# A change to a kernel

A Trainium2 kernel in raw Bass for eight cores. Each change is traced through the code before it is run; then its result is given, and at the end why.

## The inputs

From the reference program:

~~~python
D_MODEL = 1024
BATCH = 16
SEQ = 2048
DEPTH = 2
EPS = 1e-6
POOL_WINDOWS = (2, 4, 8, 16)
POOL_GROUPS = 4
POOL_DH = D_MODEL // 8
POOL_WIDTH = POOL_GROUPS * POOL_DH
CONV_WIDTH = D_MODEL // 2
CONV_K = 3
AB_IN = POOL_WIDTH + 3 * CONV_WIDTH
AB_OUT = POOL_WIDTH + CONV_WIDTH
SGU_CHUNK = 128
SGU_GROUPS = 4
SGU_DH = D_MODEL // 8
SGU_WIDTH = SGU_GROUPS * SGU_DH
SB_HEADS = 8
SB_DH = 64
SB_WIDTH = SB_HEADS * SB_DH
SB_BLOCK = 128
CD_IN = 2 * SGU_WIDTH + 3 * SB_WIDTH
CD_OUT = SGU_WIDTH + SB_WIDTH
D_FF = 4 * D_MODEL
N_AB = (DEPTH + 1) // 2
N_CD = DEPTH // 2
kernel_name = 'hybrid_pool_conv_sgu_stickbreak_trunk'
def setup_inputs(seed: int = 0) -> dict:
    key = jax.random.key(seed)
    ks = jax.random.split(key, 20)
    nrm = jax.random.normal
    f32 = jnp.float32
    res_scale = 1.0 / math.sqrt(2 * DEPTH)
    return {
        'x': nrm(ks[0], (BATCH, SEQ, D_MODEL), f32),
        'mix_norm_g': 1.0 + 0.01 * nrm(ks[1], (DEPTH, D_MODEL), f32),
        'mlp_norm_g': 1.0 + 0.01 * nrm(ks[2], (DEPTH, D_MODEL), f32),
        'ab_w_in': nrm(ks[3], (N_AB, D_MODEL, AB_IN), f32) * D_MODEL ** -0.5,
        'pool_w': nrm(ks[4], (N_AB, POOL_GROUPS, POOL_DH, POOL_DH), f32) * POOL_DH ** -0.5,
        'pool_scale': 1.0 + 0.02 * nrm(ks[5], (N_AB, POOL_GROUPS, POOL_DH), f32),
        'conv_w': nrm(ks[6], (N_AB, CONV_K, CONV_WIDTH), f32) * CONV_K ** -0.5,
        'conv_b': 0.01 * nrm(ks[7], (N_AB, CONV_WIDTH), f32),
        'ab_w_out': nrm(ks[8], (N_AB, AB_OUT, D_MODEL), f32) * AB_OUT ** -0.5 * res_scale,
        'cd_w_in': nrm(ks[9], (N_CD, D_MODEL, CD_IN), f32) * D_MODEL ** -0.5,
        'sgu_norm_g': 1.0 + 0.01 * nrm(ks[10], (N_CD, SGU_WIDTH), f32),
        'sgu_norm_b': 0.01 * nrm(ks[11], (N_CD, SGU_WIDTH), f32),
        'sgu_w': nrm(ks[12], (N_CD, SGU_GROUPS, SGU_CHUNK, SGU_CHUNK), f32) * SGU_CHUNK ** -0.5,
        'sgu_b': 1.0 + 0.01 * nrm(ks[13], (N_CD, SGU_GROUPS, SGU_CHUNK), f32),
        'cd_w_out': nrm(ks[14], (N_CD, CD_OUT, D_MODEL), f32) * CD_OUT ** -0.5 * res_scale,
        'mlp_w1': nrm(ks[15], (DEPTH, D_MODEL, D_FF), f32) * D_MODEL ** -0.5,
        'mlp_w2': nrm(ks[16], (DEPTH, D_FF, D_MODEL), f32) * D_FF ** -0.5 * res_scale,
        'final_norm_g': 1.0 + 0.01 * nrm(ks[17], (D_MODEL,), f32),
    }
~~~

## The kernel

This version passes the check below. Parts that the changes do not touch are left out, as marked.

~~~python
import contextlib
import numpy as np
import concourse.bass as bass
import concourse.mybir as mybir
from concourse.bass_utils import run_bass_kernel_spmd
F32 = mybir.dt.float32
BF16 = mybir.dt.bfloat16
AF = mybir.ActivationFunctionType
ALU = mybir.AluOpType
NCORES = 8
SEQ = 2048
D = 1024
NSEQ = 2
EPS = 1e-6
NEG = -30000.0
ENGS = ("pe", "act", "dve", "pool", "sp")
# ... lines 17 to 51 left out
    def __init__(self):
        self.w = None
        self.rs = []
class Op:
    __slots__ = ("eng", "fn", "deps", "dma", "dur", "lat", "nbytes", "idx", "late", "start", "end",
                 "sig", "chan", "val", "val2", "vc", "waits", "succ", "npend", "ready", "aset", "boost")
SEMLAT = 0.12
# ... lines 59 to 66 stand in the diff
    def alias(self, new, old):
        pend = []
        for t in old:
            if t.w is not None:
                pend.append(t.w)
            pend.extend(t.rs)
        pend = list(dict.fromkeys(pend))
        for t in new:
            t.rs = t.rs + pend
    def op(self, eng, fn, rd=(), wr=(), dur=0.1, dma=None, nbytes=0, lat=0.0, aset=None, boost=0.0):
        o = Op()
        o.boost = boost
        o.eng = eng
        o.fn = fn
        o.dma = dma
        o.dur = dur
        o.lat = lat
        o.nbytes = nbytes
        o.aset = aset
        o.idx = len(self.ops)
        o.sig = dma is not None
        deps = {}
        for t in rd:
            if t.w is not None:
                deps[t.w] = 1
        for t in wr:
            if t.w is not None:
                deps[t.w] = 1
            for r in t.rs:
                deps[r] = 1
        o.deps = list(deps)
        for t in rd:
            t.rs.append(o)
        for t in wr:
            t.w = o
            t.rs = []
        self.ops.append(o)
        return o
    def order(self):
# ... lines 106 to 120 left out
        for o in reversed(ops):
            extra = o.dur if o.eng == "pe" else o.dur * STRETCH + SLACK
            if o.dma is not None:
                extra += DMA_FIX + 2.0 * o.nbytes / 1e6 / DMA_RATE
            extra += o.lat
# ... lines 126 to 141 left out
        while len(out) < n:
            best = None
            for e in ENGS:
# ... lines 145 to 148 left out
                else:
                    continue
                if best is None or s < best[0]:
# ... lines 152 to 160 left out
            if o.aset is not None and o.aset != aset:
                if aset is not None:
                    d += 1.4
                aset = o.aset
            free[e] = s + d
            end = s + d
            if o.dma is not None:
                dma_free = max(dma_free, s + d + 0.5) + o.nbytes / 1e6 / DMA_RATE
                end = dma_free + DMA_FIX
            end += o.lat
            o.end = end
# ... lines 172 to 177 stand in the diff
                    x.ready = r
                x.npend -= 1
                if x.npend == 0:
                    heap_push(ready[x.eng], (x.ready, x.idx))
        self.seq = out
        return out
    def place_waits(self):
# ... lines 185 to 187 left out
        by = {e: [] for e in ENGS}
        for o in self.seq:
            if o.dma is not None:
                g = gen.get(o.dma, 0) + 1
                gen[o.dma] = g
                o.chan = ("dma", o.dma)
# ... lines 194 to 201 left out
            for d in sorted(o.deps, key=lambda d: -d.end):
                if o.eng == "pe" and d.eng == "pe" and d.dma is None:
                    continue
                if c.get(d.chan, -1) >= d.val:
                    continue
# ... lines 207 to 212 left out
            o.waits = list(best.values())
# ... lines 214 to 216 left out
        self.by = by
        self.dma_keys = list(gen)
        for e in ENGS:
            k = 0
            for o in by[e]:
                if o.dma is None and o.sig:
                    k += 1
                    o.val2 = k
    def prepare(self, nc, st, finals):
        esem = {e: st.enter_context(nc.semaphore("s_" + e)) for e in ENGS}
        dsem = {k: st.enter_context(nc.semaphore("d_%d" % i)) for i, k in enumerate(self.dma_keys)}
        def semval(d):
            if d.dma is not None:
                return dsem[d.dma], 16 * d.val
            return esem[d.eng], d.val2
        def run(name, eng):
            for o in self.by[name]:
# ... lines 234 to 237 left out
                if o.dma is not None:
                    ins.then_inc(dsem[o.dma], 16)
                elif o.sig:
                    ins.then_inc(esem[name], 1)
        def wait_for(eng, d):
            s, v = semval(d)
            eng.wait_ge(s, v)
# ... lines 245 to 251 left out
class GOp:
    __slots__ = ("eng", "fn", "waits", "dma", "chan", "val", "sig", "vc", "idx", "val2")
class GSched:
# ... lines 255 to 259 left out
    def alias(self, new_lts, old_lts):
        pend = []
        for t in old_lts:
            if t.w is not None:
                pend.append(t.w)
            pend.extend(t.rs)
        for t in new_lts:
            t.rs = list(t.rs) + pend
    def op(self, eng, fn, reads=(), writes=(), dma_key=None):
        o = GOp()
        o.eng = eng
        o.fn = fn
        o.dma = dma_key is not None
        o.sig = o.dma
        o.idx = len(self.ops[eng])
        deps = []
        for t in reads:
            if t.w is not None:
                deps.append(t.w)
        for t in writes:
            if t.w is not None:
# ... lines 281 to 283 left out
        waits = []
        for d in deps:
            if (not d.dma) and (not o.dma) and d.eng == "pe" and eng == "pe":
                continue
            if cur.get(d.chan, -1) >= d.val:
                continue
# ... lines 290 to 298 left out
        o.waits = list(best.values())
        if o.dma:
            g = self.dma_gen.get(dma_key, 0) + 1
            self.dma_gen[dma_key] = g
            o.chan = ("dma", dma_key)
# ... lines 304 to 357 left out
def _prep_weights(inp):
# ... lines 359 to 401 left out
    cf = np.concatenate([
        gv, rc.reshape(128, 64),
        np.tile(inp["sgu_norm_g"][0].reshape(1, 512), (128, 1)),
        np.tile(inp["sgu_norm_b"][0].reshape(1, 512), (128, 1)),
        np.tile(inp["sgu_b"][0].reshape(1, 512), (128, 1)),
        np.full((128, 512), -0.5, np.float32),
# ... lines 408 to 419 left out
    sg = np.concatenate([wT, tril], axis=1).astype(np.float32)
    return dict(wblk=wblk, wmov=wmov, cf=cf, cb=cb, sg=sg)
def _prep_new(inp):
    def col(v, n):
        return v.reshape(n, 128).T
    cf = np.zeros((128, 144), np.float32)
# ... lines 426 to 437 left out
    bsb = np.ascontiguousarray(np.broadcast_to(inp["sgu_b"][0].reshape(1, 512), (128, 512))).astype(np.float32)
# ... lines 439 to 445 left out
class GeneralBuilder:
# ... lines 447 to 449 left out
        self.S = GSched(nc)
        self.xT, self.wblk, self.wmov, self.cf_d, self.cb_d, self.sg_d, self.oT = dram
# ... lines 452 to 457 left out
        self.blk_use = 0
        self.bank_rr = 0
    def sb(self, name, shape, dt, off=None):
# ... lines 461 to 463 left out
        nbytes = n * (4 if dt == F32 else 2)
        nbytes = (nbytes + 31) // 32 * 32
# ... lines 466 to 475 left out
        self.xn, _ = self.sb("xn", [128, 8, SEQ], BF16)
        self.mix, _ = self.sb("mix", [128, 8, SEQ], BF16)
        self.wring, _ = self.sb("wring", [128, GRING, 1024], BF16)
        self.cf, _ = self.sb("cfs", [128, 2176], F32)
        self.cb, _ = self.sb("cbs", [128, 1152], BF16)
        self.wmt, _ = self.sb("wmt", [128, 512], BF16)
        self.ms, _ = self.sb("ms", [128, 2, 512], F32)
# ... lines 483 to 519 left out
        self.sgst, o = self.sb("sgst", [128, 1024], F32, off=o)
# ... lines 521 to 577 left out
        self.S.alias([t for t in cur if t not in keep], old)
# ... lines 579 to 623 left out
        S = self.S
# ... lines 625 to 631 left out
    def load_x(self, s):
        for t in range(4):
            for c in range(8):
                ts = slice(t * 512, (t + 1) * 512)
                self.S.op("sp", (lambda c, ts: (lambda e: e.dma_start(
                    out=self.hT[:, c, ts], in_=self.xT[s, c * 128:(c + 1) * 128, ts])))(c, ts),
                          writes=[self.L_h[c][t]], dma_key=("h", c, t))
    def rmsnorm(self, gcol, final_seq=None):
        S = self.S
        hT, ms, cf = self.hT, self.ms, self.cf
# ... lines 642 to 647 left out
        for t in range(4):
# ... lines 649 to 655 left out
            S.op("act", (lambda bi, m: (lambda e: e.activation(out=ms[:, m, :], in_=self.bank_ap(bi), func=AF.Ln,
                                                               scale=1.0 / D, bias=cf[:, 60:61])))(bi, m),
                 reads=[self.L_bank[bi], self.L_cf], writes=[self.L_ms[m]])
            S.op("act", (lambda m: (lambda e: e.activation(out=ms[:, m, :], in_=ms[:, m, :], func=AF.Exp,
                                                           scale=-0.5)))(m),
# ... lines 661 to 687 left out
        S = self.S
# ... lines 689 to 709 left out
    def layer0(self):
        S = self.S
        cf = self.cf
# ... lines 713 to 735 left out
        for i in range(4):
# ... lines 737 to 772 left out
            while d < wdw:
                dst = (PX1, PX2)[k % 2]
# ... lines 775 to 797 left out
    def layer1(self):
        S = self.S
        cf = self.cf
# ... lines 801 to 812 left out
        bsb = cf[:, 1152:1664]
# ... lines 814 to 938 left out
    def att_item(self, a, ln, h, Tq, b, zi, avb):
        S = self.S
# ... lines 941 to 981 left out
        def st2():
            rd = L_q + L_k + [self.L_cb, L_Lp] + ([] if first else [L_Cs])
            S.op("pe", lambda pe: zmm(pe, True), reads=rd, writes=L_z)
# ... lines 985 to 1004 left out
    def build(self, st):
        self.blk_total = self.nseq * NBLK
        self.setup()
        for s in range(self.nseq):
            assert self.blk_use == s * NBLK
            self.load_x(s)
# ... lines 1011 to 1013 left out
        return self.S.prepare(st, final_waits=self.out_ops)
class Builder:
    def __init__(self, wseq=None):
        nc = self.nc = bass.Bass("TRN2", target_bir_lowering=False)
        self.S = Sched()
# ... lines 1019 to 1021 left out
        self.cf_d = nc.dram_tensor("cf", [128, 2176], F32, kind="ExternalInput").ap()
        self.cb_d = nc.dram_tensor("cb", [128, 1152], F32, kind="ExternalInput").ap()
        self.sg_d = nc.dram_tensor("sg", [128, 1024], F32, kind="ExternalInput").ap()
        self.ncf_d = nc.dram_tensor("ncf", [128, 144], F32, kind="ExternalInput").ap()
        self.bsb_d = nc.dram_tensor("bsb", [128, 512], F32, kind="ExternalInput").ap()
        self.ncb_d = nc.dram_tensor("ncb", [128, 1408], F32, kind="ExternalInput").ap()
        self.oT = nc.dram_tensor("oT", [NSEQ, D, SEQ], F32, kind="ExternalOutput").ap()
# ... lines 1029 to 1031 left out
        self.recording = wseq is None
        self.wseq = [] if wseq is None else wseq
        self.blk_next = 0
        self.blk_use = 0
        self.blk_free = 0
        self.rr = {}
        self.finals = []
        self.alloc()
    def sb(self, name, shape, dt, at=None):
# ... lines 1041 to 1043 left out
        nbytes = (n * (2 if dt == BF16 else 4) + 31) // 32 * 32
        if at is None:
            at = self.off
            self.off += nbytes
            assert self.off <= self.lim, (name, self.off)
        return self.nc.alloc_sbuf_tensor_at(name, list(shape), dt, offset=at), at, at + nbytes
    def alloc(self):
        nc = self.nc
        new = self.sb
        self.h = [new("h%d" % s, [128, 2, 8, 512], F32)[0] for s in range(2)]
        xn = [new("xn%d" % s, [128, 2, 8, 512], BF16) for s in range(2)]
        self.xn = [x[0] for x in xn]
        hid = [new("hid%d" % i, [128, 2, 8, 512], BF16) for i in range(2)]
        self.hid = [x[0] for x in hid]
        mx = [new("mix%d" % i, [128, 2, 8, 512], BF16) for i in range(2)]
        self.mx = [x[0] for x in mx]
        self.ring = new("ring", [128, RING, 1024], BF16)[0]
        self.Kh = [new("Kh%d" % s, [128, 4, 256], BF16)[0] for s in range(2)]
        self.Vh = [new("Vh%d" % s, [128, 2, 512], BF16)[0] for s in range(2)]
        self.cf = new("cfs", [128, 144], F32)[0]
        self.R = new("R", [128, 4, 128], F32)[0]
        self.cb = new("cbs", [128, 1408], BF16)[0]
# ... lines 1066 to 1072 stand in the diff
        self.prh = [new("prh%d" % s, [128, 4, 2], F32)[0] for s in range(2)]
        self.pah = [new("pah%d" % s, [128, 4, 16], F32)[0] for s in range(2)]
        self.AT = [new("AT%d" % i, [128, 6, 128], BF16)[0] for i in range(NAT)]
        self.st6 = new("st6", [128, 8, 8], F32)[0]
        at = mx[1][1]
        self.K, _, at = new("K", [128, 4, 1024], BF16, at=at)
        self.V, _, at = new("V", [128, 8, 512], BF16, at=at)
        at = hid[0][1]
        self.XB, _, at = new("XB", [128, 1024], F32, at=at)
        self.PR, _, at = new("PR", [128, 1026], F32, at=at)
        self.Y, _, at = new("Y", [128, 1024], F32, at=at)
        self.PA, _, at = new("PA", [128, 1040], F32, at=at)
        self.X1, _, at = new("X1", [128, 1040], F32, at=at)
        self.X2, _, at = new("X2", [128, 1040], F32, at=at)
# ... lines 1087 to 1093 stand in the diff
        self.stg = [[], []]
        for s in range(2):
            at = xn[s][1]
            for j in range(2):
                self.keep[s][j], _, at = new("keep%d%d" % (s, j), [128, 768], F32, at=at)
                self.C[s][j], _, at = new("C%d%d" % (s, j), [128, 768], F32, at=at)
                self.A[s][j], _, at = new("A%d%d" % (s, j), [128, 768], BF16, at=at)
            assert at <= xn[s][2]
            for j in range(8):
                self.stg[s].append(new("stg%d%d" % (s, j), [128, 512], F32, at=xn[s][1] + j * 2048)[0])
        self.t_h = [[[T() for c in range(8)] for t in range(2)] for s in range(2)]
        self.t_xn = [[[T() for c in range(8)] for t in range(2)] for s in range(2)]
        self.t_hid = [[[T() for c in range(8)] for t in range(2)] for i in range(2)]
        self.t_mx = [[[T() for c in range(8)] for t in range(2)] for i in range(2)]
# ... lines 1108 to 1110 left out
        self.t_cf, self.t_R, self.t_cb, self.t_wmt, self.t_fl, self.t_sg, self.t_ones = T(), T(), T(), T(), T(), T(), T()
        self.t_ms = [T(), T()]
# ... lines 1113 to 1127 left out
    def mx_all(self, i):
        return [x for t in self.t_mx[i] for x in t]
# ... lines 1130 to 1133 left out
    def kv_all(self):
        return [x for a in self.t_K for x in a] + self.t_V
    def att_all(self):
        return self.t_keep + self.t_C + self.t_A
    def bank(self, kind):
        l = BANKS[kind]
        i = self.rr.get(kind, 0)
        self.rr[kind] = i + 1
        return l[i % len(l)]
# ... lines 1143 to 1149 stand in the diff
            src = self.wblk[b] if kind == 0 else self.wmov[b][:, j * 1024:(j + 1) * 1024]
            self.S.op("pool", (lambda slot, src: (lambda e: e.dma_start(out=self.ring[:, slot, :], in_=src)))(slot, src),
                      rd=gate, wr=[self.t_ring[slot]], dur=0.55, dma=("ring", slot), nbytes=230000)
            self.blk_next += 1
    def take(self, key):
        if self.recording:
            self.wseq.append(key)
        self.prefetch()
        assert self.wseq[self.blk_use] == key
        slot = self.blk_use % RING
        self.blk_use += 1
        return slot
    def release(self):
        self.blk_free = self.blk_use
        self.prefetch()
    def mms(self, out, pairs, rd, wr, dur, skip=False):
# ... lines 1166 to 1172 left out
        return self.S.op("pe", fn, rd=rd, wr=wr, dur=dur)
    def acc(self, out, l, r, start, stop, rd, wr, dur=0.22):
        return self.S.op("pe", lambda e: e.matmul(out, lhsT=l, rhs=r, start=start, stop=stop), rd=rd, wr=wr, dur=dur)
    def act(self, out, in_, func, rd, wr, n, aset=None, **kw):
        return self.S.op("act", lambda e: e.activation(out=out, in_=in_, func=func, **kw), rd=rd, wr=wr,
                         dur=0.17 + n * 0.00083, aset=aset)
    def tt(self, eng, out, a, b, op, rd, wr, dur):
        return self.S.op(eng, lambda e: e.tensor_tensor(out=out, in0=a, in1=b, op=op), rd=rd, wr=wr, dur=dur)
    def stt(self, out, a, sc, b, op0, op1, rd, wr, dur=0.8, eng="dve"):
        return self.S.op(eng, lambda e: e.scalar_tensor_tensor(out=out, in0=a, scalar=sc, in1=b, op0=op0, op1=op1),
                         rd=rd, wr=wr, dur=dur)
    def ts(self, eng, out, a, s1, s2, op0, op1, rd, wr, dur):
        kw = {} if op1 is None else {"op1": op1}
        return self.S.op(eng, lambda e: e.tensor_scalar(out=out, in0=a, scalar1=s1, scalar2=s2, op0=op0, **kw),
                         rd=rd, wr=wr, dur=dur)
    def cp(self, eng, out, a, rd, wr, dur):
        return self.S.op(eng, lambda e: e.tensor_copy(out=out, in_=a), rd=rd, wr=wr, dur=dur)
    def proj(self, key, src, t_src, evac, tiles=(0, 1), fine=False):
        slot = self.take(key)
        tr = self.t_ring[slot]
        for t in tiles:
            bi = self.bank("g")
            if fine:
# ... lines 1196 to 1199 left out
                continue
            pairs = [(self.ring[:, slot, k * 128:(k + 1) * 128], src[:, t, k, :]) for k in range(8)]
            self.mms(self.bap(bi), pairs, [tr] + list(t_src[t]), [self.t_bank[bi]], MM8)
            evac(t, bi)
        self.release()
    def setup(self):
        S = self.S
# ... lines 1207 to 1237 stand in the diff
        steps = []
        def squares(q):
            def f():
                r = range(q * 4, q * 4 + 4)
                self.act(xn[:, t, q * 4:q * 4 + 4, :], h[:, t, q * 4:q * 4 + 4, :], AF.Square,
                         [th[c] for c in r], [tx[c] for c in r], 2048)
            return f
        st = {}
        def sums():
            self.tt("dve", xn[:, t, 0:4, :], xn[:, t, 0:4, :], xn[:, t, 4:8, :], ALU.add, tx, tx[0:4], 1.22)
            self.tt("dve", xn[:, t, 0:2, :], xn[:, t, 0:2, :], xn[:, t, 2:4, :], ALU.add, tx[0:4], tx[0:2], 0.69)
            self.tt("dve", xn[:, t, 0, :], xn[:, t, 0, :], xn[:, t, 1, :], ALU.add, tx[0:2], tx[0:1], 0.43)
        def rstd():
            bi = self.bank("n")
            if fine:
                for c in range(8):
                    self.acc(self.bap(bi), self.ones[:], xn[:, t, c, :], c == 0, c == 7, [tx[c], self.t_ones], [self.t_bank[bi]])
            else:
                self.mms(self.bap(bi), [(self.ones[:], xn[:, t, 0, :])], [tx[0], self.t_ones], [self.t_bank[bi]], 0.3)
            m = self.rr.get("ms", 0) % 2
            self.rr["ms"] = m + 1
            st["m"] = m
            self.act(self.ms[m][:], self.bap(bi), AF.Ln, [self.t_bank[bi], self.t_cf], [self.t_ms[m]], 512, aset="ln",
                     scale=1.0 / D, bias=self.cf[:, 60:61])
            self.act(self.ms[m][:], self.ms[m][:], AF.Exp, [self.t_ms[m]], [self.t_ms[m]], 512, aset="ln", scale=-0.5)
        def apply(c0, c1):
            def f():
                m = st["m"]
                for c in range(c0, c1):
                    g = self.cf[:, gcol + c:gcol + c + 1]
                    if final is None:
                        self.stt(xn[:, t, c, :], h[:, t, c, :], g, self.ms[m][:], ALU.mult, ALU.mult,
                                 [th[c], self.t_ms[m], self.t_cf], [tx[c]])
# ... lines 1271 to 1276 stand in the diff
                        self.finals.append(S.op("sp", (lambda dst, j: (lambda e: e.dma_start(out=dst, in_=self.stg[s][j][:])))(dst, j),
# ... lines 1278 to 1284 stand in the diff
    def norm(self, s, gcol, final=None):
        return self.norm_tile(s, 0, gcol, final) + self.norm_tile(s, 1, gcol, final)
    def layer0_in(self, s, p, m, tiles=(0, 1), first=True, last=True):
        S = self.S
        mx, tm = self.mx[m], self.t_mx[m]
        xn, tx = self.xn[s], self.t_xn[s]
        cf = self.cf
        XB, PR, Y, PA, X1, X2, pb = self.XB, self.PR, self.Y, self.PA, self.X1, self.X2, self.pb
        t0 = tiles[0]
        W = 512 * len(tiles)
        fw = W / 1024.0
        fresh = p == 0 and t0 == 0
        more = p == 0 or tiles[-1] == 0
        def begin():
# ... lines 1299 to 1305 stand in the diff
                    bi = self.bank("pool")
                    c = (t - t0) * 512
                    self.mms(self.bap(bi), [(self.cb[:, 128 + g * 128:256 + g * 128], pb[:, c:c + 512])],
                             [self.t_cb, self.t_pb], [self.t_bank[bi]], 0.25)
                    self.act(mx[:, t, g, :], self.bap(bi), AF.Copy, [self.t_bank[bi], self.t_cf], [tm[t][g]], 512,
                             scale=cf[:, 40 + g:41 + g])
            return f
        def xb_step(i):
            def f():
                if i == 0:
                    begin()
                def ev(t, bi):
                    c = (t - t0) * 512
                    self.act(XB[:, c:c + 512], self.bap(bi), AF.Copy, [self.t_bank[bi]], [self.t_XB[t - t0]], 512)
                self.proj((0, 4 * i, 0), xn, tx, ev, tiles, fine=fresh and i == 0)
            return f
        def gc_step(i):
            def f():
                if fresh:
                    S.op("pool", lambda e: e.memset(PR[:, 0:2], 0.0), wr=[self.t_PR], dur=0.1)
                else:
                    self.cp("pool", PR[:, 0:2], self.prh[s][:, i, :], [self.t_prh[s][i]], [self.t_PR], 0.3)
                def ev(t, bi):
                    c = (t - t0) * 512
                    self.tt("dve", PR[:, 2 + c:514 + c], self.bap(bi), XB[:, c:c + 512], ALU.mult,
                            [self.t_bank[bi], self.t_XB[t - t0]], [self.t_PR], 0.69)
                self.proj((0, 4 * i + 1, 0), xn, tx, ev, tiles)
                w0, w1, w2 = (cf[:, 44 + k * 4 + i:45 + k * 4 + i] for k in range(3))
                b = cf[:, 56 + i:57 + i]
                self.act(Y[:, 0:W], PR[:, 2:2 + W], AF.Identity, [self.t_PR, self.t_cf], [self.t_Y], W, scale=w2, bias=b)
                self.stt(Y[:, 0:W], PR[:, 1:1 + W], w1, Y[:, 0:W], ALU.mult, ALU.add, [self.t_PR, self.t_Y, self.t_cf],
                         [self.t_Y], 0.15 + 1.15 * fw)
                self.stt(Y[:, 0:W], PR[:, 0:W], w0, Y[:, 0:W], ALU.mult, ALU.add, [self.t_PR, self.t_Y, self.t_cf],
                         [self.t_Y], 0.15 + 1.15 * fw)
                if more:
                    self.cp("pool", self.prh[s][:, i, :], PR[:, W:W + 2], [self.t_PR], [self.t_prh[s][i]], 0.35)
            return f
        def gb_step(i):
            def f():
                def ev(t, bi):
                    c = (t - t0) * 512
                    self.tt("dve", mx[:, t, 4 + i, :], self.bap(bi), Y[:, c:c + 512], ALU.mult,
                            [self.t_bank[bi], self.t_Y], [tm[t][4 + i]], 0.69)
                self.proj((0, 4 * i + 2, 0), xn, tx, ev, tiles)
                if i > 0:
                    pool_mm(4 - i)()
            return f
        def a_step(i):
            def f():
                g = 3 - i
                wdw = 2 ** (g + 1)
                if fresh:
                    S.op("pool", lambda e: e.memset(PA[:, 0:16], 0.0), wr=[self.t_PA[2]], dur=0.1)
                else:
                    self.cp("pool", PA[:, 0:16], self.pah[s][:, g, :], [self.t_pah[s][g]], [self.t_PA[2]], 0.37)
                def ev(t, bi):
                    c = (t - t0) * 512
                    self.act(PA[:, 16 + c:528 + c], self.bap(bi), AF.Copy, [self.t_bank[bi]], [self.t_PA[t - t0]], 512)
                self.proj((0, 4 * i + 3, 0), xn, tx, ev, tiles)
                tPA = self.t_PA[0:len(tiles)] + [self.t_PA[2]]
                src, tsrc = PA, tPA
                d = 1
                k = 0
                while d < wdw:
                    dst, td = ((X1, self.t_X1), (X2, self.t_X2))[k % 2]
                    k += 1
                    lo = 2 * d
                    self.tt("pool", dst[:, lo:16 + W], src[:, lo:16 + W], src[:, lo - d:16 + W - d], ALU.add, list(tsrc),
                            [td], 0.15 + 1.9 * fw)
                    src, tsrc = dst, [td]
                    d *= 2
                tmp, tt_ = ((X2, self.t_X2), (X1, self.t_X1))[(k - 1) % 2]
                self.stt(pb[:, 0:W], src[:, 16:16 + W], 1.0 / wdw, PA[:, 16:16 + W], ALU.mult, ALU.subtract,
                         list(tsrc) + tPA, [self.t_pb], 0.15 + 1.07 * fw)
                if fresh:
                    self.tt("dve", tmp[:, 16:32], src[:, 16:32], cf[:, 80 + g * 16:96 + g * 16], ALU.mult,
                            list(tsrc) + [self.t_cf], [tt_], 0.16)
                    self.tt("dve", pb[:, 0:16], tmp[:, 16:32], PA[:, 16:32], ALU.subtract, [tt_] + tPA,
                            [self.t_pb], 0.16)
                if more:
                    self.cp("pool", self.pah[s][:, g, :], PA[:, W:W + 16], tPA, [self.t_pah[s][g]], 0.35)
# ... lines 1387 to 1390 left out
        def end():
            pool_mm(0)()
            if last:
                S.alias(self.hid_all(0) + self.hid_all(1), self.conv_all())
        return steps, end
    def resid(self, s, c):
        def ev(t, bi):
            self.tt("dve", self.h[s][:, t, c, :], self.bap(bi), self.h[s][:, t, c, :], ALU.add,
                    [self.t_bank[bi], self.t_h[s][t][c]], [self.t_h[s][t][c]], 0.69)
        return ev
    def out_proj(self, s, l, m):
        base = 16 if l == 0 else 100
        return [(lambda c: (lambda: self.proj((0, base + c, 0), self.mx[m], self.t_mx[m], self.resid(s, c))))(c)
                for c in range(8)]
    def down_tiles(self, s, l, q):
# ... lines 1406 to 1408 left out
        def step(t, c):
            def f():
                if t == 0:
                    slots.append(self.take((0, base + q * 16 + 8 + c, 0)))
                slot = slots[c]
                bi = self.bank("g")
                pairs = [(self.ring[:, slot, k * 128:(k + 1) * 128], hd[:, t, k, :]) for k in range(8)]
                self.mms(self.bap(bi), pairs, [self.t_ring[slot]] + list(td[t]), [self.t_bank[bi]], MM8)
                self.resid(s, c)(t, bi)
                if t == 1:
                    self.blk_free += 1
                    self.prefetch()
            return f
        return [step(0, c) for c in range(8)], [step(1, c) for c in range(8)]
    def mlp(self, s, l):
        base = 24 if l == 0 else 108
        xn, tx = self.xn[s], self.t_xn[s]
        def up(q, j):
            def f():
                hd, td = self.hid[q % 2], self.t_hid[q % 2]
                def ev(t, bi):
                    tb = self.t_bank[bi]
                    self.act(self.bap(bi), self.bap(bi), AF.Relu, [tb], [tb], 450)
                    self.act(hd[:, t, j, :], self.bap(bi), AF.Square, [tb], [td[t][j]], 512)
                self.proj((0, base + q * 16 + j, 0), xn, tx, ev)
            return f
        def down(q, c):
            def f():
                self.proj((0, base + q * 16 + 8 + c, 0), self.hid[q % 2], self.t_hid[q % 2], self.resid(s, c))
# ... lines 1438 to 1442 left out
    def layer1_in(self, s, p):
        S = self.S
        mx, tm = self.mx[0], self.t_mx[0]
        xn, tx = self.xn[s], self.t_xn[s]
        cf = self.cf
# ... lines 1448 to 1450 left out
                def f():
                    if n == 0:
                        for j in range(4):
                            slots.append(self.take((1, which, j)))
                    t = n // 4
                    c0 = (n % 4) * 128
                    bi = self.bank("g")
                    pairs = [(xn[:, t, k, c0:c0 + 128], self.ring[:, slots[k // 2], (k % 2) * 512:(k % 2) * 512 + 512])
                             for k in range(8)]
                    self.mms(self.bap(bi), pairs, [self.t_ring[x] for x in slots] + tx[t], [self.t_bank[bi]], MM8)
                    evac(n, bi)
                    if n == 7:
                        self.release()
# ... lines 1464 to 1487 left out
        def gate(t, g):
            def f():
                bi = self.bank("n")
                tb = self.t_bank[bi]
                ba = self.bap(bi)
                def fn(pe):
                    ins = None
                    for n in range(4):
                        ins = pe.matmul(ba[:, n * 128:(n + 1) * 128], lhsT=self.vnb[:, t * 4 + n, g * 128:(g + 1) * 128],
                                        rhs=self.wmt[:, g * 128:(g + 1) * 128], start=True, stop=True, skip_group_check=True)
                    return ins
                S.op("pe", fn, rd=[self.t_vnb[t * 4 + n] for n in range(4)] + [self.t_wmt], wr=[tb], dur=0.3)
                b3 = ba.rearrange("p (n t) -> p n t", n=4)
                self.stt(b3, b3, cf[:, 61 + g:62 + g], self.R[:, g:g + 1, :].broadcast_to([128, 4, 128]), ALU.mult, ALU.add,
                         [tb, self.t_cf, self.t_R], [tb], 0.75)
                self.tt("dve", mx[:, t, g, :], ba, mx[:, t, g, :], ALU.mult, [tb, tm[t][g]], [tm[t][g]], 0.69)
# ... lines 1504 to 1514 left out
        def last():
            for f in gates:
                f()
            S.alias(self.hid_all(1), self.t_vnb)
        return steps, last
    def attention(self, s, p):
        S = self.S
        mx, tm = self.mx[0], self.t_mx[0]
# ... lines 1523 to 1526 left out
        def begin():
            S.alias(self.att_all(), self.xn_all(s))
            for j in range(2):
                S.op("pool", (lambda j: (lambda e: e.memset(self.A[s][j][:], 0.0)))(j), wr=[self.t_A[j]], dur=0.75)
        def unit(a, t, qb):
            def f():
# ... lines 1533 to 1551 left out
                def fz(pe):
                    ins = None
                    for lo, hi, src in segs:
                        for hh in range(2):
                            hp = slice(hh * 64, hh * 64 + 64)
                            ins = pe.matmul(self.bap(zb[hh])[:, lo:hi], lhsT=mx[hp, t, 4 + a, qb * 128:(qb + 1) * 128],
# ... lines 1558 to 1560 left out
                S.op("pe", fz, rd=rk + [tm[t][4 + a]], wr=zt, dur=0.35)
                z2 = self.ps[zb[0] // 2][:].rearrange("p (b n) -> p b n", b=2)
                k2 = keep[:].rearrange("p (b n) -> p b n", b=2)
                self.act(k2[:, :, c0:384], z2[:, :, c0:384], AF.Sigmoid, zt, [tk], 2 * (384 - c0), aset="sig", scale=-0.125)
                if c0 == 0:
                    S.op("dve", lambda e: e.tensor_tensor_scan(out=C[:, ::-1], data0=keep[:, ::-1], data1=floor[:, ::-1],
                                                               initial=1.0, op0=ALU.mult, op1=ALU.max),
                         rd=[tk, self.t_cb], wr=[tC], dur=1.75)
                else:
                    for hh in range(2):
                        lo, hi = hh * 384 + c0, hh * 384 + 384
                        S.op("dve", (lambda lo, hi: (lambda e: e.tensor_tensor_scan(
                            out=C[:, lo:hi][:, ::-1], data0=keep[:, lo:hi][:, ::-1], data1=floor[:, lo:hi][:, ::-1],
                            initial=1.0, op0=ALU.mult, op1=ALU.max)))(lo, hi),
                             rd=[tk, self.t_cb], wr=[tC], dur=0.2 + 0.0021 * (hi - lo))
                C2 = C[:].rearrange("p (b n) -> p b n", b=2)
                A2 = A[:].rearrange("p (b n) -> p b n", b=2)
                if gi > 2:
                    self.nfl = self.rr.get("fl", 0)
                    self.rr["fl"] = self.nfl + 2
                    fo = self.flags[:, self.nfl:self.nfl + 2].rearrange("p (b n) -> p b n", b=2)
                    self.cp("pool", fo, C2[:, :, 0:1], [tC], [self.t_fl], 0.5)
                self.tt("dve", A2[:, :, c0:383], C2[:, :, c0 + 1:384], C2[:, :, c0:383], ALU.subtract, [tC], [tA],
# ... lines 1584 to 1586 left out
                S.op("sp", lambda e: e.dma_start_transpose(out=self.AT[ai][:], in_=A[:]), rd=[tA], wr=[self.t_AT[ai]],
                     dur=1.4, dma=("AT", ai), nbytes=300000, lat=1.2)
# ... lines 1589 to 1603 left out
                S.op("pe", fv, rd=rv + [self.t_AT[ai]], wr=[self.t_bank[pb]], dur=0.4)
                if qb == 3:
                    self.cp("dve", mx[:, t, 4 + a, :], self.bap(pb), [self.t_bank[pb]], [tm[t][4 + a]], 0.69)
# ... lines 1607 to 1612 left out
        def end():
# ... lines 1614 to 1616 left out
            S.alias(self.xn_all(s), self.att_all())
        steps.append(end)
        return steps
    def weave(self, main, side, upto=1.0, after=0.0):
        n = len(main)
        m = len(side)
        done = 0
        for i, f in enumerate(main):
            f()
            x = ((i + 1) / n - after) / (upto - after)
            want = min(m, max(0, int(m * x + 1e-9)))
            while done < want:
                side[done]()
                done += 1
        for g in side[done:]:
            g()
    def program(self):
        self.setup()
        for p in range(2):
            if p == 0:
                for f in self.norm_tile(0, 0, 0, fine=True):
                    f()
                ma, ea = self.layer0_in(0, 0, 0, (0,), True, False)
# ... lines 1640 to 1651 stand in the diff
                           + self.norm_tile(1, 0, 0) + self.norm_tile(1, 1, 0))
                l0()
                ma, ea = self.layer0_in(1, 1, 1, (0,), True, False)
                mb, eb = self.layer0_in(1, 1, 1, (1,), False, True)
                self.weave(ma[:8] + self.out_proj(0, 0, 0) + ma[8:], [])
                ea()
                self.weave(mb, self.norm(0, 8))
                eb()
            self.weave(self.mlp(0, 0), [])
            self.weave(self.out_proj(1, 0, 1), self.norm(0, 16))
            i0, e0 = self.layer1_in(0, p)
            self.weave(i0, self.norm(1, 8), upto=0.7)
            e0()
            self.weave(self.mlp(1, 0), self.attention(0, p), upto=0.75)
            self.weave(self.out_proj(0, 1, 0), self.norm(1, 16))
            i1, e1 = self.layer1_in(1, p)
# ... lines 1668 to 1676 stand in the diff
                side = self.norm(0, 32, final=1)
            self.weave(self.mlp(1, 1)[:56], side)
            d0, d1 = self.down_tiles(1, 1, 3)
            self.weave(d0, [])
            if p == 0:
                self.weave(d1, self.norm_tile(1, 0, 32, final=0) + [lambda: self.load_x(1, 1, (0,))])
            else:
                self.weave(d1, self.norm_tile(1, 0, 32, final=1))
        for f in self.norm_tile(1, 1, 32, final=1, fine=True):
            f()
        self.flag()
    def flag(self):
        S = self.S
        n = self.rr["fl"]
        t2, t3, t4 = T(), T(), T()
        S.op("dve", lambda e: e.tensor_reduce(out=self.fl2[:, 0:1], in_=self.flags[:, 0:n], axis=mybir.AxisListType.X, op=ALU.max),
             rd=[self.t_fl], wr=[t2], dur=0.4)
# ... lines 1694 to 1696 left out
        self.flag_op = self.cp("dve", self.fl4[:, 0:1], self.bap(bi)[:, 0:1], [self.t_bank[bi]], [t4], 0.1)
        self.flag_op.sig = True
    def build(self):
        nc = self.nc
        S = self.S
        S.order()
        S.place_waits()
        with contextlib.ExitStack() as st:
            run, wait_for = S.prepare(nc, st, self.finals)
            gbar = st.enter_context(nc.semaphore("gbar"))
            dram = (self.xT, self.wblk, self.wmov, self.cf_d, self.cb_d, self.sg_d, self.oT)
            general = GeneralBuilder(nc, dram, self.ps).build(st)
            block = st.enter_context(nc.Block())
# ... lines 1710 to 1720 stand in the diff
                        eng.wait_ge(gbar, 1)
                        general(name, eng)
                return f
            block.tensor(body("pe"))
            block.scalar(body("act"))
            block.vector(body("dve"))
            block.gpsimd(body("pool"))
            block.sync(body("sp"))
# ... lines 1729 to 1736 left out
def kernel(**inputs):
# ... lines 1738 to 1750 left out
    res = run_bass_kernel_spmd(nc, in_maps, core_ids=list(range(NCORES)))
    out = np.empty((NCORES * NSEQ, SEQ, D), np.float32)
    for c in range(NCORES):
        out[c * NSEQ:(c + 1) * NSEQ] = res.results[c]["oT"].transpose(0, 2, 1)
    return out
~~~

## The check

Each version is built for the chip and then run in the instruction-level simulator with its race detector on. The run must end, and the outputs must be finite and agree with the reference within bounds. A version can fail by a data race, a semaphore race, a deadlock, NaN or inf, wrong values, a read of memory that it has not written, or a refusal by the build. The simulator fills memory that was never written with NaN and refuses most reads of bytes that still belong to an earlier tile.

## Change 1, to the kernel above

~~~diff
--- before.py
+++ after.py
@@ -59,8 +59,10 @@
 SLACK = 0.3
 STRETCH = 1.3
 MARGIN = 0.6
+DMARGIN = 5.0
+AMARGIN = 1.5
 DMA_FIX = 2.8
-DMA_RATE = 0.25
+DMA_RATE = 0.23
 class Sched:
     def __init__(self):
         self.ops = []
@@ -172,6 +174,8 @@
             out.append(o)
             for x in o.succ:
                 r = end + SEMLAT
+                if o.dma is not None and x.dma is None and o.eng == "sp":
+                    r += DMARGIN if o.lat == 0.0 else AMARGIN
                 if x.eng == "pe":
                     r = end if e == "pe" else r + MARGIN
                 if r > x.ready:
@@ -1066,7 +1070,7 @@
         self.wmt = new("wmt", [128, 512], BF16)[0]
         self.ones = new("ones", [128, 128], BF16)[0]
         self.ms = [new("ms%d" % i, [128, 512], F32)[0] for i in range(2)]
-        self.flags = new("flags", [128, 256], F32)[0]
+        self.flags = new("flags", [128, 208], F32)[0]
         self.fl2 = new("fl2", [128, 8], F32)[0]
         self.fl3 = new("fl3", [128, 2], BF16)[0]
         self.fl4 = new("fl4", [128, 2], mybir.dt.int32)[0]
@@ -1087,7 +1091,7 @@
         self.pb, _, at = new("pb", [128, 1024], BF16, at=at)
         assert at <= hid[1][2]
         self.vnb = new("vnb", [128, 8, 512], BF16, at=hid[1][1])[0]
-        self.sgst = new("sgst", [128, 1024], F32, at=mx[1][1])[0]
+        self.sgst = new("sgst", [128, 1024], F32)[0]
         self.keep = [[None, None], [None, None]]
         self.C = [[None, None], [None, None]]
         self.A = [[None, None], [None, None]]
@@ -1143,7 +1147,7 @@
     def bap(self, i):
         return self.ps[i // 2][:, (i % 2) * 512:(i % 2) * 512 + 512]
     def prefetch(self):
-        gate = [self.t_h[0][0][6]] if self.blk_use == 0 else []
+        gate = [self.t_h[0][0][4]] if self.blk_use == 0 else []
         while not self.recording and self.blk_next < len(self.wseq) and self.blk_next < self.blk_free + RING:
             slot = self.blk_next % RING
             kind, b, j = self.wseq[self.blk_next]
@@ -1207,31 +1211,31 @@
         S.op("dve", lambda e: e.memset(self.ones[:], 1.0), wr=[self.t_ones], dur=0.1)
         S.op("sp", lambda e: e.dma_start(out=self.cf[:], in_=self.ncf_d), wr=[self.t_cf], dur=0.4, dma="cf", nbytes=73728,
              boost=1000.0)
-        self.load_x(0, 0)
+        self.load_x(0, 0, (0,))
         self.prefetch()
+        self.load_x(0, 0, (1,), [self.t_h[0][0][7]])
         S.op("pool", lambda e: e.dma_start(out=self.cb[:], in_=self.ncb_d), rd=[self.t_h[0][1][7]], wr=[self.t_cb], dur=0.55,
              dma="cb", nbytes=300000)
-        S.op("sp", lambda e: e.dma_start(out=self.sgst[:], in_=self.sg_d), wr=[self.t_sg], dur=0.4, dma="sg", nbytes=524288)
-        S.op("sp", lambda e: e.dma_start(out=self.R[:].rearrange("p g t -> p (g t)"), in_=self.bsb_d), wr=[self.t_R],
-             dur=0.4, dma="bsb", nbytes=262144)
         for i in range(NAT):
             S.op("pool", (lambda i: (lambda e: e.memset(self.AT[i][:], 0.0)))(i), wr=[self.t_AT[i]], dur=0.75)
     def setup2(self):
         S = self.S
+        S.op("sp", lambda e: e.dma_start(out=self.sgst[:], in_=self.sg_d), wr=[self.t_sg], dur=0.4, dma="sg", nbytes=524288)
+        S.op("sp", lambda e: e.dma_start(out=self.R[:].rearrange("p g t -> p (g t)"), in_=self.bsb_d), wr=[self.t_R],
+             dur=0.4, dma="bsb", nbytes=262144)
         self.tt("dve", self.wmt[:], self.sgst[:, 0:512], self.sgst[:, 512:1024], ALU.mult, [self.t_sg], [self.t_wmt], 0.7)
-        S.alias(self.mx_all(1), [self.t_sg])
         bi = self.bank("n")
         self.mms(self.bap(bi), [(self.ones[:], self.wmt[:])], [self.t_ones, self.t_wmt], [self.t_bank[bi]], 0.3)
         ba = self.bap(bi)
         for g in range(4):
             self.stt(self.R[:, g, :], ba[:, g * 128:(g + 1) * 128], self.cf[:, 65 + g:66 + g], self.R[:, g, :],
                      ALU.mult, ALU.add, [self.t_bank[bi], self.t_cf, self.t_R], [self.t_R], 0.35)
-    def load_x(self, s, p, tiles=(0, 1)):
+    def load_x(self, s, p, tiles=(0, 1), after=()):
         for t in tiles:
             for c in range(8):
                 src = self.xT[s, c * 128:(c + 1) * 128, p * 1024 + t * 512:p * 1024 + (t + 1) * 512]
                 self.S.op("sp", (lambda t, c, src: (lambda e: e.dma_start(out=self.h[s][:, t, c, :], in_=src)))(t, c, src),
-                          wr=[self.t_h[s][t][c]], dur=0.45, dma=("h", s, t, c), nbytes=262144)
+                          rd=list(after), wr=[self.t_h[s][t][c]], dur=0.45, dma=("h", s, t, c), nbytes=262144)
     def norm_tile(self, s, t, gcol, final=None, fine=False):
         S = self.S
         h, xn, th, tx = self.h[s], self.xn[s], self.t_h[s][t], self.t_xn[s][t]
@@ -1271,6 +1275,13 @@
                     else:
                         j = t * 4 + c % 4
                         tw = tx[2 * (c % 4):2 * (c % 4) + 2]
+                        if fine:
+                            self.tt("pool" if c % 3 == 2 else "dve", h[:, t, c, :], h[:, t, c, :], self.ms[m][:], ALU.mult,
+                                    [th[c], self.t_ms[m]], [th[c]], 1.05 if c % 3 == 2 else 0.72)
+                            dst = self.oT[s, c * 128:(c + 1) * 128, final * 1024 + t * 512:final * 1024 + (t + 1) * 512]
+                            self.finals.append(S.op("act" if c % 2 else "sp", (lambda dst, c: (lambda e: e.dma_start(
+                                out=dst, in_=h[:, t, c, :])))(dst, c), rd=[th[c]], dur=0.4, dma=("out", s, j), nbytes=262144))
+                            continue
                         self.stt(self.stg[s][j][:], h[:, t, c, :], g, self.ms[m][:], ALU.mult, ALU.mult,
                                  [th[c], self.t_ms[m], self.t_cf], tw, dur=0.86)
                         dst = self.oT[s, c * 128:(c + 1) * 128, final * 1024 + t * 512:final * 1024 + (t + 1) * 512]
@@ -1278,7 +1289,12 @@
                                                 rd=tw, dur=0.4, dma=("out", s, j), nbytes=262144))
             return f
         def square(c):
-            return lambda: self.act(xn[:, t, c, :], h[:, t, c, :], AF.Square, [th[c]], [tx[c]], 512)
+            def f():
+                self.act(xn[:, t, c, :], h[:, t, c, :], AF.Square, [th[c]], [tx[c]], 512)
+                if final is not None:
+                    self.act(h[:, t, c, :], h[:, t, c, :], AF.Copy, [th[c], self.t_cf], [th[c]], 512,
+                             scale=self.cf[:, gcol + c:gcol + c + 1])
+            return f
         if fine:
             return [square(c) for c in range(8)] + [rstd, apply(0, 4), apply(4, 8)]
         return [squares(0), squares(1), sums, rstd, apply(0, 4), apply(4, 8)]
@@ -1299,7 +1315,7 @@
             if first:
                 S.alias(self.conv_all(), self.hid_all(0) + self.hid_all(1))
                 if m == 1:
-                    S.alias(self.mx_all(1), self.kv_all() + [self.t_sg])
+                    S.alias(self.mx_all(1), self.kv_all())
         def pool_mm(g):
             def f():
                 for t in tiles:
@@ -1640,12 +1656,13 @@
                 mb, eb = self.layer0_in(0, 0, 0, (1,), False, True)
                 self.weave(ma, self.norm_tile(0, 1, 0), upto=0.5)
                 ea()
-                self.weave(mb, [self.setup2, lambda: self.load_x(1, 0)] + self.norm(1, 0))
+                self.weave(mb, [lambda: self.load_x(1, 0, (0, 1), [self.t_mx[0][0][7]])] + self.norm(1, 0))
                 eb()
                 m1, l1 = self.layer0_in(1, 0, 1)
                 self.weave(m1[:8] + self.out_proj(0, 0, 0), [])
                 self.weave(m1[8:], self.norm(0, 8))
                 l1()
+                self.setup2()
             else:
                 m0, l0 = self.layer0_in(0, 1, 0)
                 self.weave(m0, self.norm_tile(1, 1, 32, final=0) + [lambda: self.load_x(1, 1, (1,))]
@@ -1668,9 +1685,9 @@
             self.weave(i1, self.norm(0, 24), upto=0.7)
             e1()
             m = self.mlp(0, 1)
-            self.weave(m[:32], self.attention(1, p), upto=0.85)
+            self.weave(m[:40], self.attention(1, p), upto=0.75)
             self.weave(self.out_proj(1, 1, 0), [])
-            self.weave(m[32:], self.norm(1, 24), upto=0.5)
+            self.weave(m[40:], self.norm(1, 24), upto=0.5)
             if p == 0:
                 side = self.norm(0, 32, final=0) + [lambda: self.load_x(0, 1)] + self.norm(0, 0)
             else:
@@ -1710,11 +1727,11 @@
             def body(name):
                 def f(eng):
                     run(name, eng)
+                    wait_for(eng, self.flag_op)
+                    far = eng.value_load(self.fl4[0:1, 0:1])
                     if name == "sp":
                         for d in self.finals:
                             wait_for(eng, d)
-                    wait_for(eng, self.flag_op)
-                    far = eng.value_load(self.fl4[0:1, 0:1])
                     with eng.If(far != 0):
                         if name == "sp":
                             eng.sem_inc(gbar, 1)
~~~

### Trace

1. Hunks in order.
- Scheduling constants, and a ready-time margin in `order()` for SP DMA successors.
- `flags` goes from 256 to 208 columns.
- `sgst` leaves `mx[1]` and gets its own 4096 bytes.
- The prefetch gate moves from `t_h[0][0][6]` to `[4]`.
- `setup` loads tile 0, prefetches, then loads tile 1 after `t_h[0][0][7]`. The `sg` and `bsb` loads move into `setup2`, and an alias goes.
- `load_x` gains `after`.
- The `fine` final norm works in place in `h`, with output DMAs on SP and ACT. `square` gains a Copy that multiplies by g.
- `layer0_in` loses `t_sg` from an alias.
- `setup2` moves after `l1()`.
- `m[:32]` becomes `m[:40]`.
- The flag wait and `value_load` move ahead of the waits on `finals`.

2. Can the margins in `order()` cause a deadlock? They raise only `x.ready`. An operation still enters its heap only at `x.npend == 0`, so every queue stays a topological order of the dependency graph. Waits taken from that graph cannot form a cycle.

3. Are 208 flag columns enough? Only units with `gi > 2` store, two columns each. A sequence has 2048/128 = 16 query blocks, so blocks 3 to 15 make 13. With four values of `a` and two sequences this is 13·4·2·2 = 208. The first store takes `0:2`, a middle one `104:106`, the last `206:208`. The reduce reads `0:n` with n = 208, all written. It fits exactly.

4. Space: `sgst` adds 4096 bytes and `flags` gives back 192, a growth of 3904. The printed persistent tiles without `ring` and `AT` come to: `h` 65536, `xn`, `hid` and `mx` 98304, `Kh` and `Vh` 8192, `cf` 576, `R` 2048, `cb` 2816, `wmt` 1024, `ones` 256, `ms` 4096, `flags` 832, `fl*` 96, `prh` 64, `pah` 512, `st6` 256, `sgst` 4096, in all 188704. `RING`, `NAT`, `lim` and the start offset are left out, so the total cannot be formed. The trim of `flags` hints at a tight fit, but no refusal follows from the printed lines.

5. `sgst` in its own bytes: who writes it before the multiply? `setup2` issues the `sg` DMA with `wr=[self.t_sg]`, and the next `tt` reads `[self.t_sg]`. `R` is loaded with `wr=[self.t_R]` before the `stt` that reads `t_R`. The first users of `wmt` and `R` outside `setup2` are the gates of `layer1_in`, called after the whole p == 0 branch. With nothing of `sgst` in `mx[1]`, both removed aliases protected bytes no longer shared. The move is ordered.

6. Startup: does each gate have a writer? Tile 0 of h is loaded before `self.prefetch()`, so `t_h[0][0][4].w` exists. Tile 1 reads `t_h[0][0][7]`, just written. `cb` reads `t_h[0][1][7]` after tile 1. The later `load_x(1, 0, ..., [self.t_mx[0][0][7]])` runs inside the weave of `mb`. `gb_step(3)` of `ma` wrote that token earlier. Each is a real dependency on an earlier operation.

7. The split at 40: `mlp(0, 1)` uses `xn[0]` and `hid`; `attention(1, p)` uses storage over `xn[1]` and reads `mx[0]` and the K/V storage. The weave flushes leftover side steps, so `end` with `S.alias(self.xn_all(s), self.att_all())` comes before `norm(1, 24)`. Weight keys are recorded by a first pass in the same new order, so `assert self.wseq[self.blk_use] == key` holds.

8. Final arithmetic: for each c the square reads h, then Copy writes h·g in place. The Copy depends on the square as a reader of `th[c]`, and `place_waits` skips waits only for PE against PE. `tt` then multiplies by `ms`. Result: h·g·rstd. A [P,1] scale on Copy matches the Trainium skill's ScalarE page, which lets scale be a per-partition pointer. The channels given to `"pool"` are c = 2 and 5, with SBUF operands only. The first fine call has `final is None` and gets no Copy. Values are right.

9. Issue on ACT: `run` attaches `ins.then_inc(dsem[o.dma], 16)`, and the DMA reads `th[c]`, so it waits for its producer on DVE or Pool. Data into the DMA is ordered.

10. The semaphores of these DMAs: the key is `("out", s, j)` with `j = t * 4 + c % 4`. For t = 1: c = 0 gives 4, c = 1 gives 5, c = 3 gives 7, c = 4 gives 4 again, c = 7 gives 7. So c and c+4 share a semaphore, as in the old path. What kept them apart there? The `stt` for c = 4 writes `tw`, which the DMA of c = 0 reads, so it waits for that DMA to complete before the second can issue.

11. Does the new path keep that wait? The `tt` for c = 4 writes `th[4]`, and the DMA reads `[th[4]]`. Neither names anything the DMA of c = 0 touches; `continue` skips `tw`. If the earlier generation on key 4 is g−1, DMA c = 0 is generation g and c = 4 is g+1, both able to be in flight, each adding 16. The same holds for pairs 1/5, 2/6 and 3/7. Earlier generations are safe: they read `tx`, which `square` overwrites after waiting for them.

12. Who waits at the intermediate value? SP runs `for d in self.finals: wait_for(eng, d)`, and `wait_for` waits for `16 * d.val`. For c = 0 this is 16g, which partial increments from both DMAs can meet. Does queue order close it? Both sit on one queue (c = 0 and 4 on SP, 1 and 5 on ACT), but the Trainium skill's DMA page says completion is not FIFO per issuing engine, and that two DMAs in flight sharing one semaphore let a wait pass before the earlier has landed. Queue order closes nothing. Lines 194 to 201 of `place_waits` are left out; the printed dependency loop covers only `o.deps`, where the earlier DMA does not appear.

13. Tail order: all engines still wait for `flag_op` before `value_load`, and SP still waits for every final before `gbar`. The later wait for 16(g+1) needs both DMAs whole, so the output itself is finished.

14. Weighing: deadlock, values, flag width and the moved buffers close. Space is open but unproved. The one fault met on the printed lines is in the last fine tile: reused `("out", 1, j)` semaphores lost the staging-buffer wait that serialized them, while SP still waits on the first generation's value. The output would come out right in practice, so failure depends on the detector treating those same-queue DMAs as unordered. The forecast is a semaphore race, with some room for a pass.

Verdict before the run: it fails with a semaphore race (chance of passing: 33 in 100).

### Result

The version failed with a semaphore race.

~~~text
SemaphoreRace: SP (I-57240) waits for semaphore $169 d_64 >= 48, which can be met by Activation (I-37446) (incremented it to 48) and also by Activation (I-37448) (incremented it to 64): on hardware the wait may pass after either.
~~~

## Trying a fix

Steps 10 to 12 found it: the two Activation increments of `d_64`, to 48 and 64, are generations 3 and 4 of one odd-channel pair's key, and SP's wait is the first's. Each fine channel needs its own semaphore; its already-landed `("h", s, t, c)` load provides one.

~~~diff
--- before.py
+++ after.py
@@ -1281,5 +1281,5 @@
                             dst = self.oT[s, c * 128:(c + 1) * 128, final * 1024 + t * 512:final * 1024 + (t + 1) * 512]
                             self.finals.append(S.op("act" if c % 2 else "sp", (lambda dst, c: (lambda e: e.dma_start(
-                                out=dst, in_=h[:, t, c, :])))(dst, c), rd=[th[c]], dur=0.4, dma=("out", s, j), nbytes=262144))
+                                out=dst, in_=h[:, t, c, :])))(dst, c), rd=[th[c]], dur=0.4, dma=("h", s, t, c), nbytes=262144))
                             continue
                         self.stt(self.stg[s][j][:], h[:, t, c, :], g, self.ms[m][:], ALU.mult, ALU.mult,
~~~

Each `("h", 1, 1, c)` semaphore gets two loads and then one store. The store depends through `th[c]` on both loads having landed, so its increment is ordered after every count that earlier waits name, and SP's wait for 48 has one source. Keys `("out", 1, 4)` to `("out", 1, 7)` keep their first two uses, so the semaphore total is unchanged. What remains is a second fault behind the first, or left-out bookkeeping tied to a key's issuer. Chance of passing: 88 in 100.

The patched version passed the check.

The run confirms that a store may reuse its channel's load semaphore: the race is gone and no second fault shows, though nothing was run on a chip. The patch cures the fault for the check, adds no order between stores and gives up nothing of the change. "Each fine channel needs its own semaphore" is too strong: making channel c+4 wait for channel c's store would also do. The other hunks passed together, none tested alone.

## Why change 1 failed

An increment that a wait did not count is safe when it is ordered after the wait, or after the increments that the wait counted. This rests on the detector's rule and on the Trainium skill's DMA page, by which DMAs issued by one engine need not complete in order. Before the change, the second `stt` wrote `tw`, which the first DMA read, and so supplied the order. After it, the store of channel c+4 was ordered neither after SP's wait for the store of channel c nor after that store's increments.

On a chip. Only the checker objects to this; by the code and the pages no harm to the result on a chip follows (not run).

The trace in hindsight. The forecast was right. Steps 10 to 12 decided it, and they hold. One clause is false, without effect on the verdict: step 8 says that `place_waits` skips waits only for PE against PE, but the printed loop also skips a wait already covered, by `c.get(d.chan, -1) >= d.val`. Step 14's doubt about the detector is settled: it treats the increments of these two DMAs from the same engine as unordered. The space doubt of step 4 is settled too, since the build produced a program that ran as far as the report, and the patched version passed with the same buffers. Step 2 leaned on left-out parts of `order()`, step 3 on the left-out attention loops for its four values of `a`, and step 12 named the left-out lines of `place_waits`.

To carry over. When a change removes a dependency, such as the reuse of a staging buffer, check whether it was what kept two DMAs on one semaphore apart. If it was, check whether anything waits for the lower of their two counts without the second DMA being ordered after that wait or after the first DMA.
